# A change to a kernel

A Trainium2 kernel in raw Bass. Each change is traced through the code before it is run; then its result is given, and at the end why.

## The inputs

From the reference program:

~~~python
D_MODEL = 1024
BATCH = 1
SEQ = 512
DEPTH = 1
GRID_W = 64
N_HEADS = 8
HEAD_DIM = 64
ATTN_WIDTH = N_HEADS * HEAD_DIM
CONV_WIDTH = D_MODEL // 2
CONV_K = 3
WIN_ROWS_MAX = 8
WIN_COLS = 16
Q_COL_BLOCK = 16
KEY_COL_SPAN = 32
D_FF = 4 * D_MODEL
EPS = 1e-6
NEG_INF = -1e30
PROJ_SPLITS = [ATTN_WIDTH, ATTN_WIDTH, ATTN_WIDTH, CONV_WIDTH, CONV_WIDTH, CONV_WIDTH, D_MODEL]
PROJ_WIDTH = 3 * ATTN_WIDTH + 3 * CONV_WIDTH + 2 * D_MODEL
DEPTH_2 = 2
N_A_LAYERS = DEPTH_2 // 2
N_B_LAYERS = DEPTH_2 - N_A_LAYERS
D_FF_2 = 2816
RMS_EPS = 1e-6
RWKV_HEAD = 64
RWKV_HEADS = D_MODEL // RWKV_HEAD
DECAY_LORA = 64
AAA_LORA = 64
GATE_LORA = 128
GN_EPS = 64e-5
ATT_HEAD = 64
Q_HEADS = D_MODEL // ATT_HEAD
KV_HEADS = 4
GROUP = Q_HEADS // KV_HEADS
WINDOW = 128
BLOCK = 128
KV_WIDTH = KV_HEADS * ATT_HEAD
MASK_VALUE = -1e30
_drawn_inputs = setup_inputs
def setup_inputs(seed=0):
    out = dict(first_inputs(seed))
    for name, value in second_inputs(seed + 1).items():
        if name != "x":
            out[name + "_2"] = value
    return out
def setup_inputs(seed=0):
    import zlib
    import numpy as np
    out = dict(_drawn_inputs(seed))
    spreads = {}
    factors = {'q_norm_g': 8.0,
     'k_norm_g': 8.0,
     'rwkv_w1_2': 8.0,
     'rwkv_w2_2': 8.0,
     'rwkv_gn_b_2': 3.492,
     'attn_b_q_2': 8.0}
    for name, (base, spread) in spreads.items():
        noise = np.random.default_rng([zlib.crc32(name.encode()), seed]).standard_normal(out[name].shape)
        drawn = base * np.exp(spread * noise) if base else spread * noise
        out[name] = __import__('jax').numpy.asarray(drawn.astype(out[name].dtype))
    for name, factor in factors.items():
        out[name] = (out[name] * factor).astype(out[name].dtype)
    return out
~~~

## The kernel

This version passes the check below. Parts that the changes do not touch are left out, as marked.

~~~python
from contextlib import ExitStack
import numpy as np
from concourse import mybir
from concourse.alu_op_type import AluOpType as ALU
F32 = mybir.dt.float32
F32R = mybir.dt.float32r
ACT = mybir.ActivationFunctionType
AX_X = mybir.AxisListType.X
P = 128
T = 512
D = 1024
NT = D // P
# ... lines 13 to 16 left out
CH = 64
NCH = T // CH
# ... lines 19 to 37 left out
VEC = {}
# ... lines 39 to 53 left out
NCST = _c0
# ... lines 55 to 81 left out
def na_tables():
    r, cc = np.divmod(np.arange(P), 16)
    kr, kc = np.divmod(np.arange(256), 32)
    mask = np.zeros((P, 3, 256), np.float32)
    rel_r = kr[None, :] - r[:, None] + 7
    rel_c = np.zeros((P, 3, 256), np.int64)
    for n, j in enumerate((0, 1, 3)):
        q = 16 * j + cc
        key = NA_KEY0[j] + kc
# ... lines 91 to 101 left out
def build(nc, x_in, stream, vec_in, cst_in, spread_in, restart_in, bias_in, mask_in, swa_in,
          x_out):
    ctx = ExitStack()
    with ctx:
# ... lines 106 to 114 left out
        work = sb("work", [P, 24, T])
# ... lines 116 to 125 left out
        area = sb("area", [P, 32, T])
# ... lines 127 to 131 left out
        ps = ctx.enter_context(nc.psum_tensor("ps", [P, 8, 512], F32))
        spill = nc.dram_tensor("spill", [8, P, NT, T], F32).ap()
        R_, K_, V_, LW_, A_, G_, Y_, BON_ = range(8)
        S = {n: sem(n) for n in (
            "vecs_loaded", "consts_loaded", "x_loaded", "x2_loaded", "bias_loaded", "spread_loaded", "swa_loaded", "out_stored",
            "raw0_loaded", "raw1_loaded", "hi_made", "lo_made", "slab_mm", "banks0_free", "banks1_free",
            "half_mm", "half_out", "half_sq", "hi_half", "sq_made", "sq_added", "sum_mm", "mean_made", "root_made", "diag_made", "rstd_mm", "gdiag_made", "grstd_mm",
# ... lines 139 to 145 stand in the diff
            "job_mm", "dve_jobs", "act_jobs", "pe_waited",
            "g_loaded", "g7_loaded", "gn_sq", "gn_root", "gn_affine", "gn_recip", "gn_gated", "gn_hi", "gn_lo",
# ... lines 148 to 150 left out
        def c(name, a=0, n=None, p0=0, p1=P):
            n = n if n is not None else {"ident": 128, "ones": 128, "blk64": 128, "blk1": 128, "sel": 16}.get(name, 64)
            return cst[p0:p1, CST[name] + a:CST[name] + a + n]
# ... lines 154 to 162 left out
        spread, rows16, restart = yflat[:, 0:1024], yflat[0:16, 1024:1536], yflat[:, 1536:2048]
# ... lines 164 to 167 left out
        sinks = cst[:, NCST - 16:NCST]
        p_buf = yflat[:, 0:2056].rearrange("p (b h k) -> p b h k", b=4, h=2)
        pt_buf = yflat[:, 2056:3080].rearrange("p (b h a k) -> p b h a k", b=2, h=2, a=2)
        swa_mask = work[:, 18:20, :].rearrange("p k t -> p (k t)")[:, 0:514].rearrange("p (b k) -> p b k", b=2)
        NEG_MAX, SUM, MAX, RECIP = 12, 16, 20, 24
        KEYS = (256, 257)
        def tiny(at, t, count=2):
            return small[:, at + 2 * (t % count):at + 2 * (t % count) + 2]
# ... lines 176 to 196 left out
        made = 0
# ... lines 198 to 207 left out
        made = 0
# ... lines 209 to 216 left out
        SCORE_BANKS = (6, 0)
        TURN_BANKS = (4, 2)
        STEPS = (16, 32)
# ... lines 220 to 223 left out
        kkc, rk_sums = yflat[:, 3080:3592], yflat[:, 3592:3720]
        gn_var, gn_root, gn_rstd = yflat[:, 3720:3728], yflat[:, 3728:3736], yflat[:, 3736:3744]
# ... lines 226 to 234 stand in the diff
            if name in BY_TILE:
                return area[:, BY_TILE[name] + 8 * (m % 2), :]
            if name == "v":
# ... lines 238 to 267 stand in the diff
                    ORDER.append((kind, m + late))
                if m == NT - 1 and late == 0 and kind in SPLIT_AFTER:
                    ORDER.append(("split", SPLIT_AFTER[kind]))
        TURNS = {}
        for n in range(len(ORDER) - 1):
            kinds = (ORDER[n][0], ORDER[n + 1][0])
            if kinds in BESIDE:
                TURNS[ORDER[n], ORDER[n + 1]] = BESIDE[kinds]
        ORDER += LAST
# ... lines 277 to 318 stand in the diff
            k = work[64 * h:64 * h + 64, 4 + t // 4, :].rearrange("p (r c) -> p r c", c=64)
            return [k[:, :, NA_KEY0[t % 4]:NA_KEY0[t % 4] + 32]]
# ... lines 321 to 370 left out
        def _(pool):
# ... lines 372 to 375 left out
            def split(first, end):
# ... lines 377 to 389 left out
            def rwkv_pool():
                pool.wait_ge(S["v_spilled"], 64)
                for m in range(1, NT):
                    K, R, b = rw("K", m), rw("R", m), rw("b", m)
# ... lines 394 to 425 left out
            def softmax(a):
                g0, steps = 16 * a, STEPS[a]
# ... lines 428 to 433 left out
                        nc.gpsimd.tensor_copy(vb_buf[:, t % 2, :].rearrange("p (r c) -> p r c", c=32), v).then_inc(S["at_vblk"], 1)
# ... lines 435 to 465 left out
        def _(pe):
            mm = nc.tensor.matmul
# ... lines 468 to 561 left out
            def ffn(f):
                for cn, kt in enumerate(FFN_CHUNKS):
                    key, first = f"ffn{f}_{cn}", FIRST[f"ffn{f}_in{cn}"]
# ... lines 565 to 576 left out
            def attention(a, q_of, k_of, v_of):
                g0, steps = 16 * a, STEPS[a]
                for t in range(steps + 4):
                    if a == 1 and t == 3:
                        pe.wait_ge(banks_free[1], FIRST["o2"] // 2)
# ... lines 582 to 591 stand in the diff
                        inst.then_inc(S["at_s"], 1)
                        if t < 4:
                            stay_warm(1, bank=5 if a else 4)
                    if 3 <= t <= steps + 2:
                        u = t - 3
                        if a == 0:
                            if u:
                                pe.wait_ge(S["at_vtok"], u)
                            pe.wait_ge(S["at_vblk"], u + 1)
# ... lines 601 to 603 left out
                            inst.then_inc(S["at_vt"], 1)
                        pe.wait_ge(S["at_p"], g0 + u + 1)
# ... lines 606 to 611 left out
                        inst.then_inc(S["at_pt"], 1)
                    if t >= 4:
                        u = t - 4
                        pe.wait_ge(S["at_ptsb"], g0 + u + 1)
                        if a == 0:
                            pe.wait_ge(S["at_vtok"], u + 1)
                        if u:
                            pe.wait_ge(S["at_osb"], g0 + u)
                        for h in range(2):
                            for part in range(2):
                                v = vt_buf[:, u % 2, part, 64 * h:64 * h + 64] if a == 0 else v_of(u, h, part)
                                inst = mm(ps[64 * h:64 * h + 64, 3, 0:128], v, pt_buf[:, u % 2, h, part, :],
                                          start=(part == 0), stop=(part == 1))
# ... lines 625 to 633 stand in the diff
                    inst = mm(out[64 - a:128 - a] if crossed else out[a:b], lhs[a:b], rhs[a:b], start=start, stop=stop)
                return inst
# ... lines 636 to 639 left out
            def rwkv_steps(kind, m):
                chunk = lambda tile, n: tile[:, 64 * n:64 * n + 64]
# ... lines 642 to 655 left out
                if kind == "gx":
                    for t in range(4):
                        for h in range(2):
                            inst = mm(out[64 * h:64 * h + 64, 128 * t:128 * t + 128],
                                      gn_rstd[:, 2 * t + h:2 * t + h + 1].broadcast_to([P, 64]), c("ident"), start=True, stop=True)
                    yield inst
                    return
# ... lines 663 to 668 stand in the diff
                        inst = by_head(half, chunk(rw("KabT", m), n), before_turns(chunk(rw("X", m), n), int(kind[2])))
                    elif kind[:2] == "LX":
                        y = before_turns(chunk(rw("LY" + kind[2], m), n), int(kind[2]))
# ... lines 672 to 678 left out
                    else:
                        names = PRODUCTS[kind]
                        for i in range(0, len(names), 2):
# ... lines 682 to 687 stand in the diff
                    inst = product(s, m, k, hid_hi, work_r, end, begin)
                return inst
            def output_step(kind, k):
                pe.wait_ge(S["gn_lo"], SPLITS.index(k) + 1)
# ... lines 692 to 699 stand in the diff
                seen = {}
                def made(name, count):
                    if seen.get(name, 0) < count:
                        pe.wait_ge(S[name], count)
                        seen[name] = count
                def ready(kind, m):
                    if kind == "gs":
                        pe.wait_ge(S["gn_sq"], m + 1)
                    if kind == "gx":
                        pe.wait_ge(S["gn_recip"], m + 1)
# ... lines 710 to 716 stand in the diff
                    if kind == "bonus":
# ... lines 718 to 732 stand in the diff
                    if alone:
                        ready(*second)
                    while left + others:
                        for n in range(min(ones, left)):
                            inst = next(one)
                            left -= 1
                            if not left:
                                inst.then_inc(S["job_mm"], 1)
                        for n in range(min(twos, others)):
                            inst = next(two)
                            others -= 1
                            if not others:
                                inst.then_inc(S["job_mm"], 1)
# ... lines 746 to 843 left out
                    slabs(FIRST[name], 4, hi, lo, begin=1)
# ... lines 845 to 858 stand in the diff
            out_products(0, 7, end=True).then_inc(S["slab_mm"], 1)
# ... lines 860 to 871 left out
            inst.then_inc(S["vtok_mm"], 1)
# ... lines 873 to 879 left out
        def _(act):
            af = nc.scalar.activation
# ... lines 882 to 968 left out
            def ffn(f, free=None, x_ready=None):
                if f != 2:
                    pre(f"ffn{f}_pre", free, x_ready)
                for cn, n in enumerate(FFN_CHUNKS):
                    first = FIRST[f"ffn{f}_in{cn}"]
                    key = f"ffn{f}_{cn}"
# ... lines 975 to 993 left out
                        post_slabs(f"ffn{f}_post", first + n, head=last_pair)
# ... lines 995 to 1008 stand in the diff
                        if u >= 2:
                            act.wait_ge(S["at_o"], u - 1)
                        nc.scalar.copy(vt_buf[:, u % 2, :, :], ps[:, 5, 0:256].rearrange("p (a k) -> p a k", a=2)).then_inc(S["at_vtok"], 1)
                    if 3 <= t <= steps + 2:
                        u = t - 3
                        act.wait_ge(S["at_pt"], g0 + u + 1)
                        if u >= 2:
# ... lines 1016 to 1021 stand in the diff
                    if k < NT:
# ... lines 1023 to 1025 left out
                        af(scratch[:, k % 2, :], u_now(k), ACT.Copy, scale=omu[:, NT * MIX[j] + k:NT * MIX[j] + k + 1]).then_inc(S["t_made"], 1)
                    if k == 0:
                        wait()
                    if k:
                        e = NT * j + k - 1
                        act.wait_ge(S["mix_made"], e + 1)
                        nc.scalar.copy(dst[:, k - 1, :], scratch[:, 2 + (k - 1) % 2, :]).then_inc(S["mix_hi"], 1)
# ... lines 1033 to 1101 left out
            def keys(m):
# ... lines 1103 to 1105 left out
                af(kkc, IN_K, ACT.Copy, scale=vec("k_k", m)).then_inc(S["kkc_made"], 1)
                act.wait_ge(S["a_loaded"], 16 * (m + 1))
                af(rw("K", m), in_a(m), ACT.Identity, scale=vec("k_a", m), bias=oma[:, m:m + 1]).then_inc(S["at_made"], 1)
            def decays(m):
                act.wait_ge(S["cum_made"], m + 1)
                af(grown[:, :, 1:65], cum.rearrange("p (n t) -> p n t", t=CH), ACT.Exp, scale=-DECAY).then_inc(S["grown_made"], 1)
                act.wait_ge(S["grown_made"], m + 1)
                af(cum, cum, ACT.Exp, scale=DECAY).then_inc(S["inv_made"], 1)
            def rwkv_act_jobs():
                for kind, m in ORDER:
                    if kind == "LY0":
                        act.wait_ge(S["job_mm"], JOB[kind, m])
# ... lines 1118 to 1124 stand in the diff
                    if kind == "sq":
                        act.wait_ge(S["dve_jobs"], OUT["y", m][1])
                        if m:
                            act.wait_ge(S["job_mm"], JOB["gs", m - 1])
                        af(gn_square, work[:, m, :], ACT.Square).then_inc(S["gn_sq"], 1)
                    if kind == "gq":
                        act.wait_ge(S["dve_jobs"], OUT["gs", m][1])
                        if m:
                            act.wait_ge(S["gn_recip"], m)
                        af(gn_root, gn_var, ACT.Sqrt).then_inc(S["gn_root"], 1)
                    if kind == ("gq" if m < NT - 1 else "scale"):
                        act.wait_ge(S["dve_jobs"], OUT["bonus", m][1])
                        af(work[:, 8 + m, :], work[:, 8 + m, :], ACT.Identity, bias=vec("gn_b", m)).then_inc(S["gn_affine"], 1)
                    if kind == "split":
# ... lines 1139 to 1155 stand in the diff
            nc.scalar.copy(w_hi[:, 0, :], w_raw[:, 0, :]).then_inc(S["hi_made"], 1)
            for k in range(NT):
                if k % 4 == 0:
                    act.wait_ge(S["x2_loaded"] if k else S["x_loaded"], 16)
                af(act_hi[:, k, :], x[:, k, :], ACT.Copy, scale=vec(GAIN["first"], k)).then_inc(S["uhi_made"], 1)
# ... lines 1161 to 1165 left out
            act.dma_start(spread[0:16, :], spread_in).then_inc(S["spread_loaded"], 16)
            def square_qk(i, s):
                for n in (s, 2 + s):
                    act.wait_ge(banks_free[s], 4 + n // 2)
                    af(pairs(area)[:, 8 + n // 2 * 4 + s], pairs(work)[:, n], ACT.Square).then_inc(S["qk_sq"], 1)
# ... lines 1171 to 1235 left out
        def _(dve):
# ... lines 1237 to 1239 left out
            copy = nc.vector.tensor_copy
            def add_squares(name, n):
                sq = pairs(squares(name))
# ... lines 1243 to 1286 left out
            def post_slabs(name, first, body):
# ... lines 1288 to 1297 left out
                sq = squares(name)
# ... lines 1299 to 1301 left out
            def post(name, factor):
                norm(name, factor, added=True)
                for k in range(NT + 3):
# ... lines 1305 to 1309 left out
                    elif k < NT and k % 2 and name in PRE_AFTER:
                        beside = ps[:, 2 + k // 2 % 2, :]
# ... lines 1312 to 1332 left out
            def ffn(f):
                if f != 2:
                    pre(f"ffn{f}_pre")
                for cn, n in enumerate(FFN_CHUNKS):
                    first, key = FIRST[f"ffn{f}_in{cn}"], f"ffn{f}_{cn}"
                    with dve.Fori(0, n // 2) as i:
# ... lines 1339 to 1341 left out
                        dve.wait_ge(S["gate_made"], i + (GATE_STEPS[key] + 1))
                        scaled(work[:, 8:10, :], 0).then_inc(banks_free[0], 1)
                        dve.drain()
                        dve.wait_ge(S["slab_mm"], i * 2 + (first + 2))
                        tt(banks(2), banks(2), work[:, 8:10, :], ALU.mult).then_inc(S["prod_made"], 1)
                        dve.wait_ge(S["hid_hi_made"], i + (PAIR_STEPS[key] + 1))
                        tt(pairs(hid_lo)[:, i], banks(2), pairs(hid_hi)[:, i].bitcast(F32), ALU.subtract).then_inc(banks_free[1], 1)
                    first += n
                    if cn == 0:
                        slabs(first, 4, lambda i, s: copy(pairs(ybuf)[:, i * 2 + s], banks(2 * s)).then_inc(banks_free[s], 1))
                    elif cn == 1:
                        slabs(first, 4, add_to(ybuf))
                    else:
                        post_slabs(f"ffn{f}_post", first, lambda at, p: tt(ybuf[:, at, 0:T], p, ybuf[:, at, 0:T], ALU.add))
# ... lines 1356 to 1361 stand in the diff
                        if t >= 4:
                            dve.wait_ge(S["at_pt"], g0 + t - 3)
                        for h in range(2):
# ... lines 1365 to 1370 stand in the diff
                            dve.wait_ge(S["at_exp"], g0 + t - 1)
                        ts(tiny(NEG_MAX, t), tiny(MAX, t), -1.0, None, ALU.mult).then_inc(S["at_max"], 1)
                    if 1 <= t <= steps:
                        u = t - 1
                        dve.wait_ge(S["at_exp"], g0 + u + 1)
                        if u >= 4:
                            dve.wait_ge(S["at_p"], g0 + u - 3)
                        nc.vector.reciprocal(tiny(RECIP, u, 4), tiny(SUM, u)).then_inc(S["at_recip"], 1)
                    if t >= 4:
                        u = t - 4
                        tile, j = divmod(u, 4)
                        dve.wait_ge(S["at_o"], g0 + u + 1)
                        copy(work[:, tile, 128 * j:128 * j + 128], ps[:, 3, 0:128]).then_inc(S["at_osb"], 1)
            def rwkv_dve():
# ... lines 1385 to 1433 left out
                post_slabs("mixer0_post", FIRST["rwkv_o"], lambda at, p: copy(ybuf[:, at, 0:T], p))
                post("mixer0_post", 1.0)
            def chunks(tile):
# ... lines 1437 to 1442 stand in the diff
                    dve.wait_ge(S["prep_done"], m)
                nc.vector.tensor_tensor_scan(cum, restart, IN_LW, 0.0, ALU.mult, ALU.add).then_inc(S["cum_made"], 1)
            def products_0():
                K, R, b = rw("K", 0), rw("R", 0), rw("b", 0)
# ... lines 1447 to 1449 left out
                dve.drain()
                tt(rw("rk", 0), IN_R, K, ALU.mult)
                dve.wait_ge(S["grown_made"], 1)
                tt(chunks(R), chunks(IN_R), grown[:, :, 1:65], ALU.mult).then_inc(S["rk_made"], 1)
# ... lines 1454 to 1456 left out
                dve.wait_ge(S["job_mm"], JOB["spread", 0])
                tt(kkc, kkc, ps[:, BANK["spread", 0], :], ALU.mult).then_inc(S["dve_jobs"], 1)
                dve.drain()
                tt(b, kkc, in_a(0), ALU.mult)
                tt(chunks(rw("KK", 0)), chunks(kkc), grown[:, :, 0:64], ALU.mult)
                dve.drain()
                tt(b, b, cum, ALU.mult).then_inc(S["prep_done"], 1)
# ... lines 1464 to 1470 stand in the diff
                            w = work[:, m, :]
                            dve.wait_ge(S["gn_sq"], NT)
# ... lines 1473 to 1480 left out
                    if kind == "gr":
                        dve.wait_ge(S["gn_root"], m + 1)
                        if m:
                            dve.wait_ge(S["job_mm"], JOB["gx", m - 1])
                        nc.vector.reciprocal(gn_rstd, gn_root).then_inc(S["gn_recip"], 1)
                        continue
                    if kind == "split":
                        dve.wait_ge(S["gn_hi"], SPLITS.index(m) + 1)
                        tt(work_r[:, m, :], work[:, m, :], hid_hi[:, m, :].bitcast(F32), ALU.subtract).then_inc(S["gn_lo"], 1)
                        continue
                    dve.wait_ge(S["job_mm"], JOB[kind, m])
                    if kind == "gs":
                        if m:
                            dve.wait_ge(S["gn_root"], m)
                        ts(gn_var, ps[:, 7, 128:136], GN_EPS, None, ALU.add).then_inc(S["dve_jobs"], 1)
                        continue
                    if kind[0] == "S" and kind != "spread":
                        n = int(kind[1])
# ... lines 1499 to 1504 stand in the diff
                    if kind == "gx":
                        w = work[:, m, :]
                        if m == NT - 1:
                            dve.drain()
                            inst = tt(w, w, p, ALU.mult)
                            dve.drain()
                            tt(w, w, work[:, 8 + m, :], ALU.add).then_inc(S["gn_gated"], 1)
                        else:
# ... lines 1513 to 1523 stand in the diff
                        inst = tt(chunks(rw("X", m)), chunks(rw("X", m)), mask("eye"), ALU.add)
                    elif kind[:2] == "LY":
# ... lines 1526 to 1529 left out
                    elif kind[:2] == "LX":
                        x_even = before_turns(rw("X", m), level)
                        inst = tt(x_even, half, x_even, ALU.add)
# ... lines 1533 to 1551 stand in the diff
            nc.vector.memset(spare[:], 1.0).then_inc(S["spare_set"], 1)
            dve.wait_ge(S["vecs_loaded"], 16)
# ... lines 1554 to 1675 left out
            for s in range(2):
                dve.wait_ge(S["slab_mm"], FIRST["kv"] + s + 1)
                at = VEC["b_kv"] + 2 * s
# ... lines 1679 to 1702 left out
    def put(name, w, width=256, tiles=None):
# ... lines 1704 to 1748 left out
def kernel(**inputs):
# ... lines 1750 to 1752 left out
    mask, rel_r, rel_c = na_tables()
    rpb = a["rpb"][0]
    bias = np.stack([rpb[:, rel_r, rel_c[:, n, :]] for n in range(3)], 2).transpose(1, 0, 2, 3)
# ... lines 1756 to 1770 left out
~~~

## The check

Each version is built for the chip and then run in the instruction-level simulator with its race detector on. The run must end, and the outputs must be finite and agree with the reference within bounds. A version can fail by a data race, a semaphore race, a deadlock, NaN or inf, wrong values, a read of memory that it has not written, or a refusal by the build. The simulator fills memory that was never written with NaN and refuses most reads of bytes that still belong to an earlier tile.

## Change 1, to the kernel above

~~~diff
--- before.py
+++ after.py
@@ -139,7 +139,7 @@
             "u_made", "uhi_made", "ulo_made", "uhi2_made", "ulo2_made", "t_scaled", "x_made", "x_end", "x_beside", "spare_set",
             "gate_scaled", "gate_made", "prod_made", "hid_hi_made", "sig_made", "tile_made", "merged_hi", "merged_made", "branch_made", "conv_done",
             "qk_sq", "qk_sum", "qk_mean", "qk_root", "qk_recip", "qk_bcast", "qk_done",
-            "at_s", "at_added", "at_max", "at_exp", "at_recip", "at_p", "at_pt", "at_ptsb", "at_vblk", "at_vt", "at_vtok", "at_o", "at_osb", "vtok_mm", "vtok_out",
+            "at_s", "at_added", "at_max", "at_exp", "at_recip", "at_p", "at_pt", "at_ptsb", "at_vblk", "at_vt", "at_vtok", "at_o", "at_osb", "at_sink", "vtok_mm", "vtok_out",
             "t_made", "mix_made", "mix_hi", "mix_lo", "lora_mm", "lora_lo", "lora_out", "lora_g_out", "spilled",
             "v_spilled", "lw_loaded", "a_loaded", "r_loaded", "k_loaded", "v_loaded", "kk_sq", "kk_sum", "kk_max", "kk_root", "kk_recip",
             "cum_made", "kkc_made", "at_made", "grown_made", "inv_made", "rkw_made", "rk_made", "prep_done",
@@ -226,9 +226,9 @@
         gn_square = work[:, 23, :]
         def gate(m):
             return work[:, 22 if m < NT - 1 else 21, :]
-        BY_TILE = {"R": 16, "KK": 17, "b": 18, "K": 19, "rk": 20, "dg": 21}
-        SHARED = {"KabT": 0, "KakT": 1, "Kv": 2, "RkT": 3, "RbT": 4, "X": 5, "kT": 8, "bT": 9, "vT": 10, "KKT": 11,
-                  "W": 12, "U": 13, "M": 14, "Q": 15, "C": 30, "S": 31}
+        BY_TILE = {"R": 16, "KK": 17, "dg": 18, "b": 19, "K": 20, "rk": 21}
+        SHARED = {"KabT": 0, "KakT": 1, "W": 1, "KKT": 2, "Kv": 3, "U": 3, "kT": 4, "X": 5, "RkT": 12, "vT": 13, "M": 14, "Q": 15,
+                  "C": 30, "S": 31}
         def in_a(m):
             return scratch[:, 3, :] if m % 2 == 0 else work[:, 21, :]
         def rw(name, m):
@@ -238,30 +238,36 @@
                 return area[:, 22 + m % 2, :]
             if name == "XT":
                 return area[:, 6 + m % 2, :]
+            if name in ("bT", "RbT"):
+                return area[:, 8 + 2 * (m % 2) + (name == "RbT"), :]
             if name[:2] == "LY":
                 return work[:, 16 + int(name[2]), :]
             return area[:, SHARED[name], :]
+        def rw_side_by_side(name, m, count):
+            at = {"R": BY_TILE["R"] + 8 * (m % 2), "KKT": SHARED["KKT"], "bT": 8 + 2 * (m % 2)}[name]
+            return area[:, at:at + count, :]
         def before_turns(tile, level):
             return tile.rearrange("p (a b s) -> p a b s", b=2, s=2 << level)[:, :, 0, :]
         def after_turns(tile, level):
             return tile.rearrange("p (a b s) -> p a b s", b=2, s=2 << level)[:, :, 1, :]
         def state_of(n):
             return rw("C", 0)[:, 0:64] if n == 1 else rw("S", 0)[:, 64 * n:64 * n + 64]
-        ROUND = [("W", -1), ("KakT", 0), ("U", -1), ("KKT", 0), ("gs", -2), ("LY0", 0), ("M", -1), ("C", -1), ("LX0", 0), ("gq", -2),
-                 ("LT0", 0), ("Q", -1), ("S1", -1), ("LY1", 0), ("Yo", -1), ("S2", -1), ("gr", -2), ("LX1", 0), ("kT", 0), ("S3", -1),
-                 ("LT1", 0), ("bT", 0), ("S4", -1), ("LY2", 0), ("vT", 0), ("gx", -2), ("spread", 1), ("S5", -1), ("LX2", 0), ("RkT", 0),
-                 ("LT2", 0), ("RbT", 0), ("S6", -1), ("LY3", 0), ("bonus", 0), ("Kv", 0), ("LX3", 0), ("LT3", 0), ("LY4", 0),
-                 ("y", -1), ("KabT", 1), ("sq", -1), ("LT4", 0), ("X", 1)]
-        BESIDE = {("W", "KakT"): (0, 1, 1), ("U", "KKT"): (0, 1, 1), ("LY0", "M"): (0, 1, 1), ("C", "LX0"): (4, 1, 2), ("LT0", "Q"): (0, 1, 1),
-                  ("LY1", "Yo"): (0, 2, 1), ("LX1", "kT"): (0, 1, 1), ("LT1", "bT"): (0, 1, 1), ("LY2", "vT"): (0, 1, 1),
-                  ("LX2", "RkT"): (0, 1, 1), ("LT2", "RbT"): (0, 1, 1), ("y", "KabT"): (0, 1, 1), ("LT4", "X"): (0, 1, 1)}
-        CROSSED = ("kT", "bT", "vT", "KKT", "KabT", "X", "KakT", "RkT", "RbT", "M", "Q", "C", "Yo")
-        SPLIT_AFTER = {"kT": 1, "bT": 2, "RkT": 3, "LY3": 4, "LT3": 0}
-        LAST = [("W", 7), ("U", 7), ("gs", 6), ("out", 1), ("gq", 6), ("M", 7), ("split", 5), ("C", 7), ("gr", 6), ("out", 2), ("S1", 7),
-                ("Q", 7), ("scale", 7), ("S2", 7), ("gx", 6), ("S3", 7), ("Yo", 7), ("S4", 7), ("outa", 3), ("S5", 7), ("outb", 3),
+        ROUND = [("WU", -1), ("KKT", 0), ("gs", -2), ("LY0", 0), ("gq", -2), ("MQ", -1), ("LX0", 0), ("C", -1), ("LT0", 0), ("S1", -1),
+                 ("LY1", 0), ("Yo", -1), ("gr", -2), ("S2", -1), ("K0", 0), ("LX1", 0), ("S3", -1), ("K1", 0), ("LT1", 0), ("gx", -2),
+                 ("S4", -1), ("LY2", 0), ("vT", 0), ("spread", 1), ("S5", -1), ("LX2", 0), ("LT2", 0), ("bonus", 0), ("S6", -1), ("LY3", 0),
+                 ("Kv", 0), ("LX3", 0), ("LT3", 0), ("LY4", 0), ("b0", 1), ("y", -1), ("sq", -1), ("LT4", 0), ("b1", 1), ("X", 1)]
+        BESIDE = {("WU", "KKT"): (0, 1, 1), ("MQ", "LX0"): (4, 1, 2), ("C", "LT0"): (0, 1, 1), ("LY1", "Yo"): (0, 2, 1),
+                  ("K0", "LX1"): (0, 1, 2), ("K1", "LT1"): (0, 1, 2), ("LY2", "vT"): (0, 1, 1), ("b0", "y"): (0, 1, 2), ("LT4", "b1"): (0, 2, 1)}
+        STEPS_OF = {"y": 7, "K0": 4, "K1": 4, "b0": 4, "b1": 4}
+        RESULTS = {"WU": ("W", "U"), "MQ": ("M", "Q"), "K0": ("KakT0", "RkT0", "kT0"), "K1": ("KakT1", "RkT1", "kT1"),
+                   "b0": ("KabT0", "RbT0", "bT0"), "b1": ("KabT1", "RbT1", "bT1")}
+        CROSSED = ("kT", "bT", "vT", "KKT", "KabT", "X", "KakT", "RkT", "RbT", "MQ", "C", "Yo", "K0", "K1", "b0", "b1")
+        SPLIT_AFTER = {"vT": 1, "LX2": 2, "bonus": 3, "LY3": 4, "LT3": 0}
+        LAST = [("WU", 7), ("gs", 6), ("out", 1), ("gq", 6), ("MQ", 7), ("split", 5), ("C", 7), ("gr", 6), ("out", 2), ("S1", 7),
+                ("scale", 7), ("S2", 7), ("gx", 6), ("S3", 7), ("Yo", 7), ("S4", 7), ("outa", 3), ("S5", 7), ("outb", 3),
                 ("S6", 7), ("outa", 4), ("y", 7), ("sq", 7), ("split", 6), ("outb", 4), ("out", 0), ("gs", 7), ("gq", 7), ("gr", 7), ("out", 5),
                 ("gx", 7), ("split", 7), ("out", 6)]
-        ORDER = [("spread", 0), ("KabT", 0), ("X", 0)]
+        ORDER = [("spread", 0), ("b0", 0), ("b1", 0), ("X", 0)]
         for m in range(NT):
             for kind, late in ROUND:
                 if 0 <= m + late < NT:
@@ -277,42 +283,54 @@
         SPLITS = [tile for kind, tile in ORDER if kind == "split"]
         FIRST_OUT = 1
         NO_JOB = ("sq", "gq", "gr", "scale", "split", "out", "outa", "outb")
-        BY_ACT = ("kT", "bT", "vT", "KKT", "Kv", "W", "U", "C", "Yo")
-        NEEDS = {"W": ("LT4", "KKT"), "U": ("LT4", "Kv"), "M": ("W", "bT"), "C": ("U", "kT", "vT", "bT"), "Q": ("W", "RbT"), "gs": ("y",),
-                 "Yo": ("U", "vT", "RkT", "RbT"), "Kv": ("KakT", "vT"), "S1": ("M", "C"), "y": ("S6", "Q"), "LY0": ("KabT", "X")}
+        BY_ACT = ("kT0", "kT1", "bT0", "bT1", "vT", "KKT", "Kv", "W", "U", "C", "Yo")
+        NEEDS = {"WU": ("LT4", "KKT", "Kv"), "MQ": ("W", "bT1", "RbT1"), "C": ("U", "kT1", "vT", "bT1"), "gs": ("y",),
+                 "Yo": ("U", "vT", "RkT1", "RbT1"), "Kv": ("KakT1", "vT"), "S1": ("M", "C"), "y": ("S6", "Q"), "LY0": ("KabT1", "X")}
         for n in range(2, 7):
             NEEDS[f"S{n}"] = (f"S{n - 1}",)
         for n in range(5):
-            NEEDS[f"LX{n}"] = (f"LY{n}", f"LT{n - 1}" if n else "KabT")
-            NEEDS[f"LT{n}"] = (f"LY{n}", f"LT{n - 1}" if n else "KabT")
+            NEEDS[f"LX{n}"] = (f"LY{n}", f"LT{n - 1}" if n else "KabT1")
+            NEEDS[f"LT{n}"] = (f"LY{n}", f"LT{n - 1}" if n else "KabT1")
             if n:
                 NEEDS[f"LY{n}"] = (f"LX{n - 1}",)
-        JOB, OUT, BANK, BANK_BEFORE = {}, {}, {}, {}
+        def results_of(kind):
+            return RESULTS.get(kind, (kind,))
+        JOB, OUT, BANK, BANKS_BEFORE = {}, {}, {}, {}
         counts = {"dve_jobs": 0, "act_jobs": 0}
         in_bank = {}
-        turn = 4
-        jobs = 0
-        last_turn = False
+        used = [1, 1, 1, 1, 0, 0, 0]
+        free_from = 0
+        jobs = 1
         for job in ORDER:
             if job == LAST[0]:
-                last_turn = True
+                free_from = 2
             if job[0] in NO_JOB:
                 continue
-            engine = "act_jobs" if job[0] in BY_ACT else "dve_jobs"
-            counts[engine] += 1
+            JOB[job] = jobs
             jobs += 1
-            JOB[job], OUT[job] = jobs, (engine, counts[engine])
+            for part in results_of(job[0]):
+                engine = "act_jobs" if part in BY_ACT else "dve_jobs"
+                counts[engine] += 1
+                OUT[part, job[1]] = (engine, counts[engine])
             if job[0][0] == "S" or job[0] == "gs":
                 continue
-            if last_turn:
-                BANK[job] = 2 + turn % 5 if job[0] != "gx" else 4 + job[1] % 2
-            else:
-                BANK[job] = turn % 7
-            turn += 1
-            if BANK[job] in in_bank:
-                BANK_BEFORE[job] = in_bank[BANK[job]]
-            in_bank[BANK[job]] = job
+            wide = 2 if job[0] in RESULTS else 1
+            b = min(range(free_from, 8 - wide), key=lambda b: (max(used[b:b + wide]), b))
+            BANK[job] = b
+            BANKS_BEFORE[job] = [in_bank[a] for a in range(b, b + wide) if a in in_bank]
+            for a in range(b, b + wide):
+                used[a], in_bank[a] = jobs, job
         LAST_IN_BANK = dict(in_bank)
+        def wide_result(part, kind, m):
+            b = BANK[kind, m]
+            n = results_of(kind).index(part)
+            if kind in ("WU", "MQ"):
+                return ps[:, b:b + 2, :].rearrange("p x (n c) -> p (x n) c", c=128)[:, :, 64 * n:64 * n + 64]
+            n = {"R": 0, "K": 1, "k": 2, "b": 2}[part[0]]
+            return ps[:, b:b + 2, 0:384].rearrange("p x (y c) -> p x y c", c=192)[:, :, :, 64 * n:64 * n + 64]
+        def half_tile(part, m):
+            at = 256 * int(part[-1])
+            return rw(part[:-1], m)[:, at:at + 256].rearrange("p (x y c) -> p x y c", x=2, c=64)
         def na_q(t, h):
             return work[64 * h:64 * h + 64, t // 4, 128 * (t % 4):128 * (t % 4) + 128]
         def na_k(t, h):
@@ -582,10 +600,10 @@
                     if t < steps:
                         if t >= 2:
                             pe.wait_ge(S["at_added"], g0 + t - 1)
+                        elif a == 1:
+                            pe.wait_ge(S["at_sink"], t + 1)
                         for h in range(2):
                             out = ps[:, SCORE_BANKS[t % 2] + h, :]
-                            if a == 1 and t % 4 < 2:
-                                mm(out[:, 256:257], c("ident"), sinks[:, 2 * (t // 4) + h:2 * (t // 4) + h + 1], start=True, stop=True)
                             for part, keys in enumerate(k_of(t, h)):
                                 n = 256 // len(k_of(t, h))
                                 inst = mm(out[:, n * part:n * part + n], q_of(t, h), keys, start=True, stop=True)
@@ -625,9 +643,9 @@
                         inst.then_inc(S["at_o"], 1)
             def waited():
                 pe.sem_inc(S["pe_waited"], 1)
-            PRODUCTS = {"kT": ("K", "dg"), "bT": ("b", "dg"), "vT": ("v", None), "KKT": ("KK", None), "KabT": ("b", "KK"), "X": ("KK", "b"),
-                        "KakT": ("K", "KK"), "RkT": ("K", "R"), "RbT": ("b", "R"), "Kv": ("KakT", "vT"), "W": ("XT", "KKT"), "U": ("XT", "Kv"),
-                        "M": ("W", "bT"), "Q": ("W", "RbT"), "C": ("kT", "vT", "bT", "U"), "Yo": ("vT", "RkT", "U", "RbT")}
+            PRODUCTS = {"vT": ("v", None), "KKT": ("KK", None), "X": ("KK", "b"), "Kv": ("KakT", "vT"),
+                        "C": ("kT", "vT", "bT", "U"), "Yo": ("vT", "RkT", "U", "RbT")}
+            WIDE = {"WU": ("XT", "KKT", 2), "MQ": ("W", "bT", 2), "K0": ("K", "R", 3), "K1": ("K", "R", 3), "b0": ("b", "R", 3), "b1": ("b", "R", 3)}
             def by_head(out, lhs, rhs, start=True, stop=True, crossed=False):
                 for a in (0, 64):
                     b = a + 64
@@ -663,6 +681,16 @@
                 if kind == "bonus":
                     yield mm(out, rk_sums, rw("rk", m), start=True, stop=True)
                     return
+                if kind in WIDE:
+                    name, beside, count = WIDE[kind]
+                    width = 64 * count
+                    per_bank = 512 // width
+                    first = 4 if kind in ("K1", "b1") else 0
+                    for n in range(STEPS_OF.get(kind, NCH)):
+                        at = BANK[kind, m] + n // per_bank, width * (n % per_bank)
+                        rhs = rw_side_by_side(beside, m, count)[:, :, 64 * (first + n):64 * (first + n) + 64]
+                        yield by_head(ps[:, at[0], at[1]:at[1] + width], chunk(rw(name, m), first + n), rhs, crossed=kind in CROSSED)
+                    return
                 for n in range(NCH):
                     half = out[:, 32 * n:32 * n + 32]
                     if kind[:2] == "LY":
@@ -682,6 +710,11 @@
                             rhs = c("cen" if kind == "vT" else "eye") if names[i + 1] is None else chunk(rw(names[i + 1], m), n)
                             inst = by_head(chunk(out, n), chunk(rw(names[i], m), n), rhs, start=(i == 0), stop=(i + 2 == len(names)), crossed=kind in CROSSED)
                     yield inst
+            def emptied(b):
+                kind, m = LAST_IN_BANK[b]
+                for part in results_of(kind):
+                    engine, count = OUT[part, m]
+                    pe.wait_ge(S[engine], count)
             def out_products(s, k, begin=False, end=False):
                 pe.wait_ge(S["gn_lo"], SPLITS.index(k) + 1)
                 for m in range(2):
@@ -692,8 +725,7 @@
                 if k == FIRST_OUT:
                     slab_start(FIRST["rwkv_o"], 0, 0)
                     for b in range(2):
-                        engine, count = OUT[LAST_IN_BANK[b]]
-                        pe.wait_ge(S[engine], count)
+                        emptied(b)
                 for m in ((0, 1) if kind == "out" else (0,) if kind == "outa" else (1,)):
                     product(0, m, k, hid_hi, work_r, False, k == FIRST_OUT)
             def rwkv_pe(begin, end):
@@ -710,7 +742,7 @@
                     if kind == "spread":
                         pe.wait_ge(S["kk_recip"], 1)
                         pe.wait_ge(S["kkc_made"], m + 1)
-                    if kind == "KabT":
+                    if kind == "b0":
                         pe.wait_ge(S["prep_done"], m + 1)
                     if kind == "vT":
                         pe.wait_ge(S["v_loaded"], 16 * (m + 1))
@@ -718,15 +750,16 @@
                         pe.wait_ge(S["rkw_made"], m + 1)
                     for need in NEEDS.get(kind, ()):
                         made(*OUT[need, m])
-                    if (kind, m) in BANK_BEFORE:
-                        made(*OUT[BANK_BEFORE[kind, m]])
+                    for last, tile in BANKS_BEFORE.get((kind, m), ()):
+                        for part in results_of(last):
+                            made(*OUT[part, tile])
                     waited()
                 def in_turn(first, second, alone, ones, twos):
                     ready(*first)
                     if not alone:
                         ready(*second)
                     one, two = rwkv_steps(*first), rwkv_steps(*second)
-                    left, others = 7 if first[0] == "y" else 8, 8
+                    left, others = STEPS_OF.get(first[0], NCH), STEPS_OF.get(second[0], NCH)
                     for n in range(alone):
                         next(one)
                         left -= 1
@@ -845,14 +878,13 @@
             slab(FIRST["v"], 1, 0, act_hi, act_lo)
             slab(FIRST["v"], 1, 1, act_hi, act_lo, middle=lambda: rwkv_pe(0, 1))
             stay_warm(6, bank=7)
-            rwkv_pe(1, 3)
+            rwkv_pe(1, 2)
             pe.wait_ge(banks_free[0], FIRST["rwkv_o"] // 2)
             pe.wait_ge(banks_free[1], FIRST["rwkv_o"] // 2)
-            rwkv_pe(3, len(ORDER))
+            rwkv_pe(2, len(ORDER))
             slab_start(FIRST["rwkv_o"], 0, 1)
             for b in (2, 3):
-                engine, count = OUT[LAST_IN_BANK[b]]
-                pe.wait_ge(S[engine], count)
+                emptied(b)
             order = (1, 2, 3, 4, 0, 5, 6, 7)
             for k in order[:2]:
                 out_products(1, k, k == FIRST_OUT)
@@ -995,14 +1027,6 @@
             def attention(a):
                 g0, steps = 16 * a, STEPS[a]
                 for t in range(steps + 3):
-                    if t < steps:
-                        act.wait_ge(S["at_max"], g0 + t + 1)
-                        if t >= 2:
-                            act.wait_ge(S["at_recip"], g0 + t - 1)
-                        for h in range(2):
-                            p = p_buf[:, t % 4, h, 0:KEYS[a]]
-                            inst = af(p, p, ACT.Exp, bias=tiny(NEG_MAX, t)[:, h:h + 1], accum_out=tiny(SUM, t)[:, h:h + 1])
-                        inst.then_inc(S["at_exp"], 1)
                     if a == 0 and 3 <= t <= steps + 2:
                         u = t - 3
                         act.wait_ge(S["at_vt"], u + 1)
@@ -1016,6 +1040,14 @@
                             act.wait_ge(S["at_o"], g0 + u - 1)
                         nc.scalar.copy(pt_buf[:, u % 2, :, :, :],
                                        ps[:, TURN_BANKS[u % 2], :].rearrange("p (h a k) -> p h a k", h=2, a=2)).then_inc(S["at_ptsb"], 1)
+                    if t < steps:
+                        act.wait_ge(S["at_max"], g0 + t + 1)
+                        if t >= 2:
+                            act.wait_ge(S["at_recip"], g0 + t - 1)
+                        for h in range(2):
+                            p = p_buf[:, t % 4, h, 0:KEYS[a]]
+                            inst = af(p, p, ACT.Exp, bias=tiny(NEG_MAX, t)[:, h:h + 1], accum_out=tiny(SUM, t)[:, h:h + 1])
+                        inst.then_inc(S["at_exp"], 1)
             def mix(j, wait):
                 dst = hid_hi if j in (1, 4) else act_hi
                 for k in range(NT + 1):
@@ -1118,7 +1150,7 @@
                         af(rk_sums, c("blk1"), ACT.Copy, scale=vec("r_k", m)).then_inc(S["rkw_made"], 1)
                         if m + 1 < NT:
                             keys(m + 1)
-                    if kind == "LX0" and m + 1 < NT:
+                    if kind == "LY1" and m + 1 < NT:
                         decays(m + 1)
                     if kind == "LY0" and m + 1 == NT:
                         hi_next(FIRST["rwkv_o"], 0, 0)
@@ -1139,17 +1171,24 @@
                         act.wait_ge(S["gn_gated"], m + 1)
                         act.wait_ge(S["dve_jobs"], OUT["Q", NT - 2][1])
                         nc.scalar.copy(hid_hi[:, m, :], work[:, m, :]).then_inc(S["gn_hi"], 1)
-                    if kind not in BY_ACT:
+                    if kind in NO_JOB:
                         continue
-                    act.wait_ge(S["job_mm"], JOB[kind, m])
-                    p = ps[:, BANK[kind, m], :]
-                    if kind == "U":
-                        inst = af(rw("U", m), p, ACT.Copy, scale=-1.0)
-                    elif kind == "Yo":
-                        inst = nc.scalar.copy(work[:, m, :], p)
-                    else:
-                        inst = nc.scalar.copy(rw(kind, m), p)
-                    inst.then_inc(S["act_jobs"], 1)
+                    for part in results_of(kind):
+                        if part not in BY_ACT:
+                            continue
+                        act.wait_ge(S["job_mm"], JOB[kind, m])
+                        if part == "W":
+                            inst = nc.scalar.copy(rw("W", m).rearrange("p (n t) -> p n t", t=CH), wide_result(part, kind, m))
+                        elif part == "U":
+                            inst = af(rw("U", m).rearrange("p (n t) -> p n t", t=CH), wide_result(part, kind, m), ACT.Copy, scale=-1.0)
+                        elif kind in RESULTS:
+                            act.wait_ge(S["dve_jobs"], OUT[results_of(kind)[1], m][1])
+                            inst = nc.scalar.copy(half_tile(part, m), wide_result(part, kind, m))
+                        elif kind == "Yo":
+                            inst = nc.scalar.copy(work[:, m, :], ps[:, BANK[kind, m], :])
+                        else:
+                            inst = nc.scalar.copy(rw(kind, m), ps[:, BANK[kind, m], :])
+                        inst.then_inc(S["act_jobs"], 1)
             act.wait_ge(S["spare_set"], 1)
             act.wait_ge(S["vecs_loaded"], 16)
             act.wait_ge(raw_loaded[0], 16)
@@ -1356,6 +1395,12 @@
                 post(f"ffn{f}_post", 0.5)
             def attention(a, heads_bias):
                 g0, steps = 16 * a, STEPS[a]
+                def sinks_of(t):
+                    b = SCORE_BANKS[t % 2]
+                    return copy(ps[:, b:b + 2, 256:257], sinks[:, 2 * (t // 4):2 * (t // 4) + 2].unsqueeze(2))
+                if a == 1:
+                    for t in range(2):
+                        sinks_of(t).then_inc(S["at_sink"], 1)
                 for t in range(steps + 4):
                     if t < steps:
                         dve.wait_ge(S["at_s"], g0 + t + 1)
@@ -1365,6 +1410,9 @@
                             inst = nc.vector.tensor_tensor_reduce(p_buf[:, t % 4, h, 0:KEYS[a]], ps[:, SCORE_BANKS[t % 2] + h, 0:KEYS[a]],
                                                                   heads_bias(t)[:, h, :], 1.0, 2 * MASKED, ALU.add, ALU.max,
                                                                   tiny(MAX, t)[:, h:h + 1])
+                        if a == 1 and t + 2 < steps and (t + 2) % 4 < 2:
+                            dve.drain()
+                            inst = sinks_of(t + 2)
                         inst.then_inc(S["at_added"], 1)
                         dve.drain()
                         if t >= 2:
@@ -1437,6 +1485,8 @@
                 return tile.rearrange("p (n t) -> p n t", t=CH)
             def mask(name):
                 return c(name).unsqueeze(1).broadcast_to([P, NCH, 64])
+            def mask4(name):
+                return c(name).unsqueeze(1).unsqueeze(1).broadcast_to([P, 2, 2, 64])
             def scan(m):
                 dve.wait_ge(S["lw_loaded"], 16 * (m + 1))
                 if m:
@@ -1464,7 +1514,7 @@
             def rwkv_dve_jobs():
                 dve.wait_ge(S["v_spilled"], 64)
                 for kind, m in ORDER[1:]:
-                    if kind in BY_ACT or kind in ("gq", "out", "outa", "outb"):
+                    if kind in BY_ACT or kind in ("WU", "gq", "out", "outa", "outb"):
                         continue
                     if kind == "sq":
                         if m == NT - 1:
@@ -1499,6 +1549,23 @@
                         inst = tt(state_of(n + 1), ps[:, 7, 64 * (n % 2):64 * (n % 2) + 64], rw("C", m)[:, 64 * n:64 * n + 64], ALU.add)
                         inst.then_inc(S["dve_jobs"], 1)
                         continue
+                    if kind == "MQ":
+                        tt(chunks(rw("M", m)), chunks(rw("dg", m)), wide_result("M", kind, m), ALU.subtract).then_inc(S["dve_jobs"], 1)
+                        tt(chunks(rw("Q", m)), chunks(rw("R", m)), wide_result("Q", kind, m), ALU.subtract).then_inc(S["dve_jobs"], 1)
+                        continue
+                    if kind in RESULTS:
+                        for part in results_of(kind):
+                            if part in BY_ACT:
+                                continue
+                            p = wide_result(part, kind, m)
+                            if part[:4] == "KabT":
+                                tt(half_tile("XT" + part[-1], m), p, mask4("firstT"), ALU.mult)
+                            inst = tt(half_tile(part, m), p, mask4("strict" if part[0] == "K" else "incl"), ALU.mult)
+                            if part == "KabT1":
+                                dve.drain()
+                                inst = tt(chunks(rw("XT", m)), chunks(rw("XT", m)), mask("eye"), ALU.add)
+                            inst.then_inc(S["dve_jobs"], 1)
+                        continue
                     p = ps[:, BANK[kind, m], :]
                     level = int(kind[2]) if kind[0] == "L" else None
                     half = p[:, 0:256].rearrange("p (a s) -> p a s", s=2 << level) if kind[0] == "L" else None
@@ -1513,11 +1580,6 @@
                             inst = stt(out=w, in0=w, scalar=vec("gn_g", m), in1=p, op0=ALU.mult, op1=ALU.mult)
                     elif kind == "spread":
                         inst = tt(kkc, kkc, p, ALU.mult)
-                    elif kind == "KabT":
-                        tt(chunks(rw("XT", m)), chunks(p), mask("firstT"), ALU.mult)
-                        tt(chunks(rw("KabT", m)), chunks(p), mask("strict"), ALU.mult)
-                        dve.drain()
-                        inst = tt(chunks(rw("XT", m)), chunks(rw("XT", m)), mask("eye"), ALU.add)
                     elif kind == "X":
                         tt(chunks(rw("X", m)), chunks(p), mask("first"), ALU.mult)
                         dve.drain()
@@ -1533,19 +1595,13 @@
                     elif kind[:2] == "LT":
                         x_odd = after_turns(rw("XT", m), level)
                         inst = tt(x_odd, half, x_odd, ALU.add)
-                    elif kind == "M":
-                        inst = tt(rw("M", m), rw("dg", m), p, ALU.subtract)
-                    elif kind == "Q":
-                        inst = tt(rw("Q", m), rw("R", m), p, ALU.subtract)
                     elif kind == "y":
                         dve.wait_ge(S["act_jobs"], OUT["Yo", m][1])
                         inst = tt(work[:, m, 64:T], p[:, 64:T], work[:, m, 64:T], ALU.add)
-                    elif kind == "bonus":
+                    else:
                         inst = tt(work[:, 8 + m, :], p, rw("v", m), ALU.mult)
-                    else:
-                        inst = tt(chunks(rw(kind, m)), chunks(p), mask("strict" if kind == "KakT" else "incl"), ALU.mult)
                     inst.then_inc(S["dve_jobs"], 1)
-                    if kind == "LY0" and m + 1 < NT:
+                    if kind == "LT0" and m + 1 < NT:
                         scan(m + 1)
             for q in range(2):
                 nc.vector.memset(ybuf[:, 4:8, q * (T + 1):q * (T + 1) + 1], 0.0)
~~~

### Trace

1. Hunks in the order of the diff.
 - A semaphore `at_sink` is added.
 - `BY_TILE` and `SHARED` move tiles of `area`. `bT`/`RbT` go to tiles 8/9 or 10/11 by parity, and `rw_side_by_side` is new.
 - `ROUND`, `BESIDE`, `LAST` and `SPLIT_AFTER` are rewritten. `WU`, `MQ`, `K0`, `K1`, `b0` and `b1` become two-bank jobs.
 - Banks are chosen by least recent use (`used`). `JOB` starts at 1, and `wide_result` and `half_tile` are new.
 - PE attention drops the sink matmul and waits `at_sink`.
 - PE gets `WIDE` and `emptied`, and readiness goes over `BANKS_BEFORE`. The split becomes `rwkv_pe(1, 2)`, then `(2, ...)`.
 - ACT attention moves the exponent after the two copies. `decays` moves to `LY1`, and copies go per part.
 - DVE writes sinks into column 256, evacuates the wide jobs, and runs `scan` at `LT0`.

2. Do the side-by-side operands name the right tiles? `K0` takes `("K", "R", 3)`, so `area[16:19]` for even m is R, KK, dg. The three columns per chunk are K with R, KK and dg, which are the old RkT, KakT and kT. The map `{"R": 0, "K": 1, "k": 2, "b": 2}` gives RkT 0, KakT 1, kT 2, and RbT 0, KabT 1, bT 2. `WU` reads tiles 2:4, KKT and Kv. `MQ` reads 8:10 or 10:12, bT and RbT. All match the old products, and the crossed set keeps MQ, K and b crossed and WU plain.

3. Shapes. For count 3 the width is 192 and `per_bank` 2, so four steps fill columns 0:384 of two banks. `wide_result` reads [P,2,2,64], and `half_tile` splits 256 columns as 2x2x64. For `K1`, first = 4 reads chunks 4..7, written at column 256. For count 2 the width is 128, 4 per bank, and eight steps fill two banks, read as eight chunks of 128 because 512 = 4*128. No matmul crosses a 2 KiB bank. Each is a single start/stop product, so clearing bits elsewhere in the bank hurts no open sum. The PSUM outputs are fp32, and each DVE op has one PSUM input.

4. Bank choice. `spread` 0: `used` is [1,1,1,1,0,0,0], so bank 4. `b0` 0: banks 5 and 6. `b1`: banks 0 and 1. X: bank 2. Only b0 runs before the `banks_free` waits, and banks 0..3 come after them. For width 2, `range(0, 6)` ends at b = 5, so bank 7 stays with S and gs. In `LAST`, free_from = 2 leaves banks 0 and 1 to the output slab, guarded by `emptied`, which waits all parts.

5. Can a second job of a pair raise `job_mm` first? MQ/LX0: 4 alone, then 4 rounds of 1 and 2, and MQ's last is issued first. K0/LX1: 4 rounds, K0 first. b0/y: b0 has 4, y has 7 as 2,2,2,1, and b0 ends first in round 4. LT4/b1: 8 as 2s and 4 as 1s, LT4 first. LY1/Yo: LY1 ends first. The Trainium skill says matmuls complete in program order, so counts agree with `JOB`.

6. Shared tiles. Tile 1 holds KakT, then W: KakT(m) is last read by Kv(m), and W(m) is written after the WU(m) job, which needs Kv. W(m) is last read by MQ(m), before K0(m+1) in order, and DVE waits that job. Tile 3 holds Kv, then U: U(m) is read by C and Yo in the next round, before Kv(m+1). Tiles 4 and 12 (kT, RkT) are rewritten at K0/K1, after Yo(m-1) and C(m-1). KKT(m+1) runs beside WU(m), but its copy waits its own later job number. KabT is rewritten at b0(m+1), after LY4(m). The parity of bT/RbT is needed because MQ(m), C(m) and Yo(m) come after b0(m+1), and it is there.

7. Do ACT and DVE read one bank together? For K0, DVE does KakT0 then RkT0, and ACT waits `OUT[results_of(kind)[1], m]`, which is RkT0, before kT0. For b0 it waits RbT0. W and U are both ACT, M and Q both DVE. The next PE writer waits every part of `BANKS_BEFORE`. Bank collisions there are closed.

8. XT on DVE: KabT0 writes half 0 of XT, KabT1 half 1, then `dve.drain()` precedes adding eye over the whole tile. RbT1 follows and is waited by MQ; LY0 needs KabT1 and X. dg: it is now read first at b0, not kT. In products_0 no write follows the `prep_done` increment, and b0 waits it. For m >= 1 the Pool lines are left out.

9. `scan` and `decays`: DVE scans m+1 after LT0, and ACT waits `cum_made` at LY1, later in `ORDER`. DVE up to LT0 needs nothing ACT does after LY1. gs precedes MQ, so its read of bank 7 is ordered before S1, which needs M from the same DVE queue. The splits come in order 1,2,3,4,0,5,6,7, as `order` on PE expects.

10. ACT attention at trip 3: the copy waits PE's transpose of u = 0, which needs `at_p` 1, built from exponent 0 done at trip 0. PE's score 3 waits at_added 2 (steps 0 and 1). At a middle trip t, DVE trip t-1 needs at_o of t-5, PE trip t-1, needing ptsb of t-5 from ACT trip t-2. No cycle arises. The last trips have no exponent and only drain.

11. Sinks: t = 0 writes column 256 of banks 6 and 7, t = 1 of banks 0 and 1, and PE waits at_sink 1 and 2. At t = 2, after both reductions and a drain, sinks for step 4 go to banks 6 and 7, and PE step 4 waits at_added g0+3, which is that increment. Steps 2 and 3 reuse the values; PE writes only 0:256 there. Start clears bits, not data, as the Trainium skill states of PSUM. At t = 30 and 31 the guard `t + 2 < steps` stops it. Shapes [P,2,1] match. `sinks` holds what the identity product gave.

12. Are banks 0, 1, 6 and 7 idle when DVE makes its first two sink writes? DVE waits the q2 slabs before them, which covers banks 0 and 1 for those. PE's later `vtok_mm` products and the banks they use are left out, so a collision cannot be shown or excluded from printed lines.

13. No printed line fails. The riskiest new access is the pair of first sink writes; on PE's side `at_sink` orders the scores after them. A race in left-out vtok lines stays the main doubt. The forecast is a pass.

Verdict before the run: it passes the check (chance of passing: 71 in 100).

### Result

The version passed the check. It also gave the right result on a Trainium2 chip.

## Why change 1 passed

A near version failed with a data race:

~~~text
PsumBankConflict: PSUM bank conflict (core 0): Activation READ(ps) and the earlier DVE READ(ps) both use PSUM bank 5, partitions 0-31, and nothing orders them: the earlier instruction is DVE instruction #555 and engine Activation is only synchronized with DVE instructions through #552.
Prior Instruction I-18454 : DVE TensorTensor out=[dt.float32@area_set+4608:[[16384, 128], [1, 256]]] in=[dt.float32@ps_set+2560:[[4096, 128], [512, 2], [192, 2], [1, 64]], dt.float32@cst_set+705:[[1361, 128], [0, 2], [0, 2], [1, 64]]] op=AluOpType.mult  update:S[dve_jobs]++1
[cut]
~~~

From that version to this one:

~~~diff
--- before.py
+++ after.py
@@ -257,5 +257,5 @@
                  ("S4", -1), ("LY2", 0), ("vT", 0), ("spread", 1), ("S5", -1), ("LX2", 0), ("LT2", 0), ("bonus", 0), ("S6", -1), ("LY3", 0),
                  ("Kv", 0), ("LX3", 0), ("LT3", 0), ("LY4", 0), ("b0", 1), ("y", -1), ("sq", -1), ("LT4", 0), ("b1", 1), ("X", 1)]
-        BESIDE = {("WU", "KKT"): (0, 1, 1), ("MQ", "LX0"): (3, 1, 2), ("C", "LT0"): (0, 1, 1), ("LY1", "Yo"): (0, 2, 1),
+        BESIDE = {("WU", "KKT"): (0, 1, 1), ("MQ", "LX0"): (4, 1, 2), ("C", "LT0"): (0, 1, 1), ("LY1", "Yo"): (0, 2, 1),
                   ("K0", "LX1"): (0, 1, 2), ("K1", "LT1"): (0, 1, 2), ("LY2", "vT"): (0, 1, 1), ("b0", "y"): (0, 1, 2), ("LT4", "b1"): (0, 2, 1)}
         STEPS_OF = {"y": 7, "K0": 4, "K1": 4, "b0": 4, "b1": 4}
@@ -1183,4 +1183,5 @@
                             inst = af(rw("U", m).rearrange("p (n t) -> p n t", t=CH), wide_result(part, kind, m), ACT.Copy, scale=-1.0)
                         elif kind in RESULTS:
+                            act.wait_ge(S["dve_jobs"], OUT[results_of(kind)[1], m][1])
                             inst = nc.scalar.copy(half_tile(part, m), wide_result(part, kind, m))
                         elif kind == "Yo":
~~~

The tight place is a two-bank job that both DVE and ACT empty. `b0` gives `("KabT0", "RbT0", "bT0")`: DVE takes the first two and ACT takes `bT0` from the same banks. The job's `job_mm` count releases both engines at once. The PSUM page says two engines on one bank and quadrant collide, reads against reads included.

What keeps it right is `act.wait_ge(S["dve_jobs"], OUT[results_of(kind)[1], m][1])`. It waits for `RbT0`, the last DVE part.

The near version lacked that line. In its message the DVE read starts at element 2560, which is bank 5, where the allocator puts `b0` of tile 0. The output at 4608 is tile 9, `RbT`, 256 columns wide. So the DVE side is `RbT0`. The Activation instruction is not printed; likely it is the `bT0` copy.

The other differing line, `("MQ", "LX0"): (3, 1, 2)` against 4, is a separate matter. With 3 alone, four rounds finish the 8 steps of LX0 while MQ has one left. LX0 would then raise `job_mm` first, and readers of M could start early. The run stopped at a tile-0 `b0` read, before any MQ, so that consequence is not run. With 4, MQ's last step is issued before LX0's in the last round.

The trace in hindsight. Step 7 decided it: it found the ACT wait on the second DVE part for `K0` and `b0`. Step 5 closed the other line that differs, the order within MQ/LX0.

Step 4 is false in "Only b0 runs before the banks_free waits": `rwkv_pe(0, 1)` also runs `spread` of tile 0 there, in bank 4. The finding stands, since neither job uses banks 0 to 3.

Step 12 rested on left-out lines, both for the `vtok_mm` products and for what stands just before DVE's `attention`. The pass settles its doubt for the simulator: no bank conflict was reported at the first sink writes. Step 13 ranked that place above the ACT/DVE evacuation, where the near version really broke. Step 8 left the Pool writers for later tiles open.

To carry over. When one PSUM job's results are split between ACT and DVE, check that a wait orders the two engines' reads of the shared banks, besides the wait on the matmuls. When two jobs are interleaved and share a counter, recount which one ends first.
